# A change to a kernel

A Trainium2 kernel in raw Bass. Each change is traced through the code before it is run; then its result is given, and at the end why.

## The inputs

From the reference program:

~~~python
D_MODEL = 1024
BATCH = 1
SEQ = 256
DEPTH = 2
HEAD_DIM = 64
SWA_Q_HEADS = 8
SWA_KV_HEADS = 2
SWA_WINDOW = 128
SWA_BLOCK = 128
MOBA_HEADS = 8
MOBA_BLOCK = 256
MOBA_TOPK = 3
MOBA_Q_CHUNK = 128
GLA_HEADS = 4
GLA_DK = 64
GLA_DV = 128
GLA_GATE_RANK = 16
GLA_GATE_TEMP = 16.0
GLA_CHUNK = 64
N_BRANCH = 3
SWA_OUT_W = SWA_Q_HEADS * HEAD_DIM
MOBA_OUT_W = MOBA_HEADS * HEAD_DIM
GLA_OUT_W = GLA_HEADS * GLA_DV
D_FF = 2816
N_EXPERTS = 8
TOP_K = 2
D_FF_EXPERT = 1408
RMS_EPS = 1e-6
N_DENSE = (DEPTH + 1) // 2
N_MOE = DEPTH // 2
IN_WIDTHS = (SWA_Q_HEADS * HEAD_DIM, SWA_KV_HEADS * HEAD_DIM, SWA_KV_HEADS * HEAD_DIM,
             MOBA_HEADS * HEAD_DIM, MOBA_HEADS * HEAD_DIM, MOBA_HEADS * HEAD_DIM,
             GLA_HEADS * GLA_DK, GLA_HEADS * GLA_DK, GLA_HEADS * GLA_DV, GLA_HEADS * GLA_DV,
             GLA_GATE_RANK, N_BRANCH * D_MODEL)
IN_TOTAL = sum(IN_WIDTHS)
kernel_name = 'hybrid_swa_moba_gla_moe_block'
_drawn_inputs = setup_inputs
def setup_inputs(seed: int = 0) -> dict:
    key = jax.random.key(seed)
    ks = jax.random.split(key, 20)
    f32 = jnp.float32
    def nrm(k, shape, scale):
        return jax.random.normal(k, shape, f32) * scale
    def gain(k, shape):
        return 1.0 + 0.02 * jax.random.normal(k, shape, f32)
    return {
        'x': nrm(ks[0], (BATCH, SEQ, D_MODEL), 1.0),
        'norm1_g': gain(ks[1], (DEPTH, D_MODEL)),
        'w_in': nrm(ks[2], (DEPTH, D_MODEL, IN_TOTAL), D_MODEL ** -0.5),
        'swa_sinks': nrm(ks[3], (DEPTH, SWA_Q_HEADS), 0.5),
        'gla_w_gate': nrm(ks[4], (DEPTH, GLA_GATE_RANK, GLA_HEADS * GLA_DK), GLA_GATE_RANK ** -0.5),
        'gla_b_gate': nrm(ks[5], (DEPTH, GLA_HEADS * GLA_DK), 0.1),
        'gla_norm_g': gain(ks[6], (DEPTH, GLA_OUT_W)),
        'w_branch_a': nrm(ks[7], (DEPTH, SWA_OUT_W, D_MODEL), SWA_OUT_W ** -0.5),
        'w_branch_b': nrm(ks[8], (DEPTH, MOBA_OUT_W, D_MODEL), MOBA_OUT_W ** -0.5),
        'w_branch_c': nrm(ks[9], (DEPTH, GLA_OUT_W, D_MODEL), GLA_OUT_W ** -0.5),
        'w_o': nrm(ks[10], (DEPTH, D_MODEL, D_MODEL), D_MODEL ** -0.5),
        'norm2_g': gain(ks[11], (DEPTH, D_MODEL)),
        'ffn_w_gate': nrm(ks[12], (N_DENSE, D_MODEL, D_FF), D_MODEL ** -0.5),
        'ffn_w_up': nrm(ks[13], (N_DENSE, D_MODEL, D_FF), D_MODEL ** -0.5),
        'ffn_w_down': nrm(ks[14], (N_DENSE, D_FF, D_MODEL), D_FF ** -0.5),
        'moe_router': nrm(ks[15], (N_MOE, D_MODEL, N_EXPERTS), D_MODEL ** -0.5),
        'moe_w_gate': nrm(ks[16], (N_MOE, N_EXPERTS, D_MODEL, D_FF_EXPERT), D_MODEL ** -0.5),
        'moe_w_up': nrm(ks[17], (N_MOE, N_EXPERTS, D_MODEL, D_FF_EXPERT), D_MODEL ** -0.5),
        'moe_w_down': nrm(ks[18], (N_MOE, N_EXPERTS, D_FF_EXPERT, D_MODEL), D_FF_EXPERT ** -0.5),
        'final_norm_g': gain(ks[19], (D_MODEL,)),
    }
def setup_inputs(seed=0):
    import zlib
    import numpy as np
    out = dict(_drawn_inputs(seed))
    spreads = {}
    factors = {}
    for name, (base, spread) in spreads.items():
        noise = np.random.default_rng([zlib.crc32(name.encode()), seed]).standard_normal(out[name].shape)
        drawn = base * np.exp(spread * noise) if base else spread * noise
        out[name] = jnp.asarray(drawn.astype(out[name].dtype))
    for name, factor in factors.items():
        out[name] = (out[name] * factor).astype(out[name].dtype)
    return out
~~~

## The kernel

This version passes the check below. Parts that the changes do not touch are left out, as marked.

~~~python
from contextlib import ExitStack
import concourse.bass as bass
from concourse import mybir
F32 = mybir.dt.float32
F32R = mybir.dt.float32r
U32 = mybir.dt.uint32
I32 = mybir.dt.int32
ALU = mybir.AluOpType
ACT = mybir.ActivationFunctionType
AX = mybir.AxisListType
P = 128
T, D, LAYERS = 256, 1024, 2
# ... lines 13 to 21 left out
A0, B0, C0, G0 = 0, 768, 2304, 3856
SW = 386
SLABS = {
# ... lines 25 to 31 left out
    "B0": (B0, 384, [("f", 0, 2, "bq", 0), ("f", 2, 1, "bq", 2)]),
    "B1": (B0 + 384, 384, [("f", 0, 1, "bq", 3), ("f", 1, 2, "bk", 0)]),
    "B2": (B0 + 768, 256, [("f", 0, 2, "bk", 2)]),
    "B3": (B0 + 1024, 256, [("t", 0, 0, 256), ("t", 1, 0, 256)]),
    "B4": (B0 + 1280, 256, [("t", 0, 0, 256), ("t", 1, 0, 256)]),
# ... lines 37 to 40 left out
PIECES = {
# ... lines 42 to 44 left out
    "B3": [(0, 256, "bv", 0)],
    "B4": [(0, 256, "bv", 256)],
# ... lines 47 to 53 left out
def down_groups(tiles):
    head = (tiles - 2) % DK
    return [(0, head)] + [(k, DK) for k in range(head, tiles - 2, DK)] + [(tiles - 2, 2)]
GROUPS = down_groups(FT)
DOWN = [(g, h) for g in range(len(GROUPS) - 2) for h in range(2)] + [(g, h) for h in range(2) for g in (len(GROUPS) - 2, len(GROUPS) - 1)]
DOWN_END = {h: max(j for j, (_, hh) in enumerate(DOWN) if hh == h) for h in range(2)}
def hid_slab(k):
# ... lines 61 to 74 stand in the diff
BEHIND = {("C0", 0): 0, ("branch", 7): 0, ("branch", 8): 0, ("wof", 2): 1, ("down", DOWN_END[0]): 0, ("down", DOWN_END[1]): 0}
STEPS = {l: mixer_steps(l) + ([("norm2", 0)] + dense_steps() if l == 0 else [("xT", 0)]) for l in range(LAYERS)}
def sizes(step):
    name, i = step
    if name in SLABS:
        return 2, len(SLABS[name][2]), 0, 0
    if name in ("norm", "norm2"):
        return 0, 0, 2, 0
    if name == "xT":
        return 0, 0, ROW_BANKS, 0
    if name in ("avT", "z", "bT", "kdT"):
        return 0, 0, 1, 0
    if name in ("aT", "u", "oC"):
# ... lines 88 to 94 stand in the diff
    if name in ("wo", "wof", "gate", "up"):
        return 2, ((FCOLS if name in ("gate", "up") else OCOLS)[i][1] // P + 1) // 2, 0, 0
    assert name == "down"
    return 1, 4 if i == 0 else 0, 0, 0
FIRST = {}
_at = [0, 0, 0, 0]
for _l in range(LAYERS):
    for _s in STEPS[_l]:
        FIRST[_l, _s] = tuple(_at)
# ... lines 104 to 112 left out
def splits_before(l, step):
    n = FIRST[l, step][0] + LEAD
    return range(n + (step == ("up", 0)), min(n + BEHIND.get(step, sizes(step)[0]), UNITS0))
def split_at_norm(step):
    n = FIRST[0, ("up", 0)][0] + LEAD
    return range(n, n + (step == ("gate", 0)))
def splits_behind(l, step):
    n = FIRST[l, step][0] + LEAD
# ... lines 121 to 128 left out
BANKS = 4
HEAVY, LIGHT = 96, 64
OV = HEAVY - LIGHT
SLOTS = HEAVY + LIGHT
# ... lines 133 to 138 left out
OV_CUTS = (((0, 384, 0), (384, 320, 0)), ((0, 320, 64), (320, 384, 0)))
# ... lines 140 to 152 left out
def e_place(u):
    turn, at = (0, u) if u < 24 else (1, u - 24)
    if turn == 0 or at < 8:
        chunk, j, size = at // 8, at % 8, 2 * HALF_E
    else:
        chunk, j, size = 1 + (at - 8) // FET, (at - 8) % FET, D
# ... lines 159 to 167 left out
E_GROUP = [u // 4 for u in range(len(E_UNITS))]
E_GROUPS = E_GROUP[-1] + 1
LAST_UNIT = {}
for _l in range(LAYERS):
    for _s in STEPS[_l]:
        _u, _b, _, _ = sizes(_s)
        for _n in range(_b):
            _end = FIRST[_l, _s][0] + _u - 1 if _s[0] != "down" else FIRST[_l, ("down", DOWN_END[_n // 2])][0]
            LAST_UNIT[FIRST[_l, _s][1] + _n] = _end
# ... lines 177 to 194 left out
def starts(blocks):
    at, out = 0, {}
    for b in blocks:
        out[b] = at
        at += P * b[-3] * b[-1]
    return out
def build(nc, t):
    with ExitStack() as ctx:
# ... lines 203 to 205 left out
        def sem(name):
            return ctx.enter_context(nc.semaphore(name))
# ... lines 208 to 241 left out
        ident = sb("ident", [P])
# ... lines 243 to 261 left out
        xhat = sb("xhat", [TT, D])
# ... lines 263 to 284 left out
        pT = sb("pT", [4, 3 * P])
# ... lines 286 to 298 left out
        xT = xhat[:, :, :].rearrange("p a b -> p (a b)").rearrange("p (k c) -> p k c", k=KD)
# ... lines 300 to 302 left out
        weighed = pT[:, :, :].rearrange("p a b -> p (a b)").rearrange("p (a b) -> p a b", a=6)
# ... lines 304 to 321 left out
        ps = ctx.enter_context(nc.psum_tensor("ps", [P, 2 * BANKS, 512], F32))
        s_x = [sem(f"s_x{h}") for h in range(3)]
        s_first, first_hi, first_lo = sem("s_first"), sem("first_hi"), sem("first_lo")
        in_hi, in_lo, sq_done, sq_folded = sem("in_hi"), sem("in_lo"), sem("sq_done"), sem("sq_folded")
        rstd_ready, diag_ready = sem("rstd_ready"), sem("diag_ready")
        silu_done, prod_done, prod_hi, prod_lo = sem("silu_done"), sem("prod_done"), sem("prod_hi"), sem("prod_lo")
        s_gain, s_small = sem("s_gain"), sem("s_small")
        s_normg = sem("s_normg")
        normg_used = sem("normg_used")
        s_grow = sem("s_grow")
        loaded = [sem(f"loaded{i}") for i in range(RING)]
        loaded_e = [sem(f"loaded_e{i}") for i in range(len(E_UNITS) // 2)]
        hi_done, lo_done, w_used = sem("hi_done"), sem("lo_done"), sem("w_used")
        ident_ready, consts, aT_zero, wg_zero = sem("ident_ready"), sem("consts"), sem("aT_zero"), sem("wg_zero")
        pool_seq = sem("pool_seq")
        aux_done = sem("aux_done")
        proj_free = [sem(f"proj_free{i}") for i in range(BANKS)]
        aux_free = [sem(f"aux_free{i}") for i in range(BANKS)]
        part_hi = sem("part_hi")
        dseq, aseq = sem("dseq"), sem("aseq")
        sq_sum, mean_sq, root = sem("sq_sum"), sem("mean_sq"), sem("root")
# ... lines 343 to 349 stand in the diff
        h_hi_ready, h_lo_ready = sem("h_hi_ready"), sem("h_lo_ready")
        scale_known, scale_filled, scale_ready = sem("scale_known"), sem("scale_filled"), sem("scale_ready")
        route_ready = sem("route_ready")
        iters_ready, moe_zero, sel_ready, x_sum, x_rows = sem("iters_ready"), sem("moe_zero"), sem("sel_ready"), sem("x_sum"), sem("x_rows")
        e_used, xe_ready, xe_filled = sem("e_used"), sem("xe_ready"), sem("xe_filled")
        logits_done, logits_copied = sem("logits_done"), sem("logits_copied")
        hid_filled, sg_ready, hid_ready = sem("hid_filled"), sem("sg_ready"), sem("hid_ready")
        turn0_filled, turn0_read = sem("turn0_filled"), sem("turn0_read")
        turn1_filled, turn1_read = sem("turn1_filled"), sem("turn1_read")
        y_filled, y_hi_ready, y_split = sem("y_filled"), sem("y_hi_ready"), sem("y_split")
        added_filled, added = sem("added_filled"), sem("added")
        x_gain_ready, row_scale_ready = sem("x_gain_ready"), sem("row_scale_ready")
        out_ready, out_ready_a, s_out = sem("out_ready"), sem("out_ready_a"), sem("s_out")
# ... lines 363 to 369 left out
        def e_unit(u):
            _, _, _, k, _, c = E_UNITS[u]
            at, size = e_place(u)
            return e_ring[:, at:at + size].rearrange("p (k c) -> p k c", k=k)
        def proj_bank(n):
            return ps[:, n % BANKS, :]
        def aux_bank(n):
            return ps[:, BANKS + n % BANKS, :]
        def projected(eng, n):
            eng.wait_ge(w_used, LAST_UNIT[n] + 1)
        def aux_filled(eng, n):
            eng.wait_ge(aux_done, n + 1)
        def proj_read(eng, n):
            eng.wait_ge(proj_free[n % BANKS], n // BANKS + 1)
        def aux_read(eng, n):
            eng.wait_ge(aux_free[n % BANKS], n // BANKS + 1)
        def slab_read(eng, l, name):
            first = FIRST[l, (name, 0)][1]
# ... lines 388 to 396 left out
        def block_of(row, at, k, c):
            return row[at:at + P * k * c].rearrange("(p k c) -> p k c", p=P, k=k)
# ... lines 399 to 403 left out
        def _(sp):
# ... lines 405 to 419 left out
            early_at = FIRST[1, ("branch", 4)][0]
            for n, (src, k, w) in enumerate(static_units):
                if n == early_at:
                    sp.wait_ge(aux_done, FIRST[1, ("V3", 0)][2] + 2)
# ... lines 424 to 434 left out
                if n == FIRST[1, ("C4", 0)][0] + 1:
# ... lines 436 to 443 left out
            sp.wait_ge(aux_done, ROUTER_AUX + 1)
            for u in free_later["router"]:
                expert_load(u, (0, 1))
            sp.wait_ge(aux_done, ROUTER_AUX + 2)
# ... lines 448 to 454 left out
            with sp.Fori(1, iters) as i:
                experts = [sp.value_load(ids[0:1, bass.ds(i * 2 + e, 1)], min_val=0, max_val=NE - 1) for e in range(2)]
                for u in range(len(E_UNITS)):
                    at = E_GROUP[e_before(u)] + 1 - (E_GROUPS if u < 24 else 0)
                    sp.wait_ge(e_used, i * E_GROUPS + at)
# ... lines 460 to 465 left out
        def _(pool):
# ... lines 467 to 475 left out
            link(pool.memset(ident[:, :], 0.0))
            select(ident[:, :], ALU.not_equal, 0, [[-1, P]], 1.0, 1).then_inc(ident_ready, 1)
# ... lines 478 to 484 left out
            for b in range(2):
                for blk in (0, 2):
                    link(select(mask[:, b, blk * P:(blk + 1) * P], ALU.is_ge, 0, [[-1, P]], NEG, 1))
# ... lines 488 to 504 left out
            pool.wait_ge(w_used, FIRST[1, ("norm", 0)][0])
# ... lines 506 to 511 left out
            for at, r in enumerate(WANT):
                ins = pool.memset(want[:, at:at + 1], float(r))
# ... lines 514 to 519 left out
        def _(act):
# ... lines 521 to 525 left out
            def split_hi(n):
                k = unit_size(n)
                act.wait_ge(*load_of(n))
                act.activation(slot(n, "hi", k), slot(n, "raw", k), ACT.Copy).then_inc(hi_done, 1)
# ... lines 530 to 538 left out
            def exponentials(l, quad):
                act.wait_ge(q_max, 4 * l + quad + 1)
                sm = xhat[:, :, :].rearrange("p a b -> p (a b)")
                for h in range(4):
                    for tt in range(TT):
                        at, w = 3 * P * h + P * tt, P * (tt + 1)
                        ins = act.activation(sm[:, at:at + w], sm[:, at:at + w], ACT.Exp,
                                             bias=qm[:, h, tt:tt + 1], accum_out=ql[:, h, tt:tt + 1])
                if quad < 2:
                    ins = act.activation(qs[:, :, :], qs[:, :, :], ACT.Exp)
                ins.then_inc(q_exp, 1)
            def input_hi(m, k0, k1):
                for k in range(k0, k1):
                    c = GAIN_OF[m] * KD + k
                    act.activation(in_T(m)[0][:, k, :], xf[:, k, :], ACT.Copy, scale=gain[:, c:c + 1]).then_inc(in_hi, 1)
            def input_squares(k0, k1):
                act.activation(xT[:, k0:k1, :], xf[:, k0:k1, :], ACT.Square).then_inc(sq_done, 1)
            def y_high(l, s):
                k0, k1 = OCOLS[s][0] // P, sum(OCOLS[s]) // P
                act.wait_ge(y_ready, y_banks(l, s))
                act.activation(hT_hi[:, k0:k1, :], xT[:, k0:k1, :], ACT.Copy).then_inc(y_hi_done, 1)
            def rows_bank(s, tt):
                a = FIRST[1, ("xT", 0)][2] + min(2 * s + tt, ROW_BANKS - 1)
                w = OCOLS[s][1]
                aux_filled(act, a)
                return a, aux_bank(a)[:, tt * w:(tt + 1) * w] if s == 2 else aux_bank(a)[:, 0:w]
            def rows_hi(s, tt):
                _, bank = rows_bank(s, tt)
                act.activation(row_part(0, s, tt), bank, ACT.Copy).then_inc(h_hi_ready, 1)
# ... lines 568 to 572 left out
            def rows_out(s, tt):
                a, bank = rows_bank(s, tt)
                c0, w = OCOLS[s]
                ins = act.activation(x[:, tt, c0:c0 + w], bank, ACT.Copy).then_inc(x_rows, 1)
                if s < 2 or tt == 1:
                    act.wait_ge(x_rows, 2 * s + tt + 1)
                    act.sem_inc(aux_free[a % BANKS], 1)
            def slab_added(eng, s):
                first = FIRST[1, ("wo", s)][1]
# ... lines 582 to 584 left out
            for l in range(LAYERS):
                for step in STEPS[l]:
                    name, i = step
                    n, p, a, _ = FIRST[l, step]
# ... lines 589 to 592 left out
                    if name in SOFTMAX_IN:
                        exponentials(l, SOFTMAX_IN[name])
# ... lines 595 to 601 left out
                    if name == "norm" and l == 0:
# ... lines 603 to 607 left out
                        act.activation(slot(0, "hi", half), slot(0, "raw", half), ACT.Copy).then_inc(first_hi, 1)
# ... lines 609 to 613 left out
                        act.activation(slot(0, "hi", 2 * half)[:, half:], slot(0, "raw", 2 * half)[:, half:], ACT.Copy).then_inc(hi_done, 1)
# ... lines 615 to 618 left out
                        act.activation(slot(1, "hi", 2 * half)[:, 0:half], slot(1, "raw", 2 * half)[:, 0:half], ACT.Copy).then_inc(first_hi, 1)
                        input_hi(0, 6, 8)
                        act.activation(slot(1, "hi", 2 * half)[:, half:], slot(1, "raw", 2 * half)[:, half:], ACT.Copy).then_inc(hi_done, 1)
# ... lines 622 to 630 left out
                    elif name == "down" and i in DOWN_END.values():
                        h = DOWN[i][1]
                        d = FIRST[0, ("down", 0)][1] + 2 * h
# ... lines 634 to 640 left out
                    elif name == "xT":
# ... lines 642 to 644 left out
                        act.activation(ehid[:, 0:T], aux_bank(ROUTER_AUX)[:, 0:T], ACT.Copy).then_inc(logits_copied, 1)
# ... lines 646 to 651 left out
                    elif name in SLABS:
                        if name in ("G6", "G7", "G8"):
                            g = int(name[1]) - 1
                            first = 0 if name == "G6" else GATE_BLOCKS[g][0]
# ... lines 656 to 658 left out
                        for b, bank in enumerate(SLABS[name][2]):
# ... lines 660 to 663 left out
                            for c, w, dst, at in PIECES[name]:
                                func = ACT.Silu if dst == "cr" else ACT.Copy
                                ins = act.activation(buf[dst][:, tt, at:at + w], proj_bank(p + b)[:, c:c + w], func,
                                                     scale=nrm[:, 4, tt:tt + 1])
                            ins.then_inc(proj_free[(p + b) % BANKS], 1)
                    elif name == "avT":
                        aux_filled(act, a)
                        act.activation(buf["av"][:, :, :], aux_bank(a)[:, 0:T].rearrange("p (a b) -> p a b", a=TT), ACT.Copy
                                       ).then_inc(aux_free[a % BANKS], 1)
                    elif step == ("branch", 0):
                        slab_read(act, l, "G8")
# ... lines 675 to 678 left out
                    elif name == "z":
                        aux_filled(act, a)
# ... lines 681 to 688 left out
                        act.activation(gl_b[:, :, :], gl_b[:, :, :], ACT.Exp).then_inc(b_exp, 1)
                    elif name == "oC":
                        for par in range(2):
                            aux_filled(act, a + par)
                            for j in range(4):
                                ins = act.activation(oc[:, par, j * GDV:(j + 1) * GDV], aux_bank(a + par)[:, j * GDV:(j + 1) * GDV],
                                                     ACT.Square, accum_out=gn[:, 0, 4 * par + j:4 * par + j + 1])
# ... lines 696 to 705 stand in the diff
                            aux_filled(act, a + g)
                            if name == "oCT":
                                out, src = oT_hi[:, 2, 2 * g:2 * g + 2, :], aux_bank(a + g).rearrange("p (a b) -> p a b", a=2)
                            else:
                                out, src = oT_hi[:, br, 2 * (int(name[1]) % 2) + g, :], aux_bank(a + g)[:, 0:T]
                            act.activation(out, src, ACT.Copy).then_inc(part_hi, 1)
                    elif name == "wo" and i:
# ... lines 713 to 724 left out
                    elif name == "up":
                        c0, w = FCOLS[i]
                        act.wait_ge(prod_done, i + 1)
                        act.activation(hidT_hi[:, c0 // P:(c0 + w) // P, :], hu[:, 0:w // P, :], ACT.Copy).then_inc(prod_hi, 1)
# ... lines 729 to 731 left out
            def gathered(i):
                for g in range(3):
                    act.wait_ge(xe_filled, i * 3 + g + 1)
                    for k in range(3 * g, min(3 * g + 3, KD)):
                        at = (k - 3 * g) * SLOTS
                        ins = act.activation(xe[:, k, :], ps[:, 2 + g, at:at + SLOTS], ACT.Copy,
# ... lines 738 to 753 left out
            def weighted(h):
                act.activation(y_hi[:, h * HALF:(h + 1) * HALF], ps[:, 5 + h, :], ACT.Copy,
                               scale=slot_scale[:, 0:1]).then_inc(y_hi_ready, 1)
            def weighted_over():
                for h in range(2):
                    rows = slice(2 * OV * h, 2 * OV * (h + 1))
                    act.activation(y2[rows, h, :], ps[rows, 7, :], ACT.Copy, scale=slot_scale[rows, 2:3]).then_inc(y_hi_ready, 1)
# ... lines 761 to 782 left out
            act.activation(ehid[:, 0:HALF], ps[:, 6, :], ACT.Copy, scale=slot_scale[:, 0:1]).then_inc(y_hi_ready, 1)
# ... lines 784 to 788 left out
            for tt in range(TT):
                act.wait_ge(x_gain_ready, tt + 1)
                act.activation(out_rows[:, tt, 0:HALF], x_gain[:, tt, :], ACT.Copy, scale=nrm[:, 4, tt:tt + 1]).then_inc(out_ready_a, 1)
# ... lines 792 to 795 left out
        def _(dve):
# ... lines 797 to 824 left out
                rsqrt(nrm[:, 4, :], nrm[:, 3, :], nrm[:, 5, :], root, m + 1)
            def probabilities(l, quad):
                sm = quad_scores()
                dve.wait_ge(q_exp, 4 * l + quad + 1)
                if quad < 2:
                    link(dve.tensor_tensor(ql[:, :, :], ql[:, :, :], qs[:, :, :], ALU.add))
                link(dve.reciprocal(ql[:, :, :], ql[:, :, :]))
# ... lines 832 to 837 stand in the diff
                hi, lo = in_T(m)
                for k in range(k0, k1):
                    c = GAIN_OF[m] * KD + k
                    dve.wait_ge(in_hi, m * KD + k + 1)
                    dve.scalar_tensor_tensor(out=lo[:, k, :], in0=xf[:, k, :], scalar=gain[:, c:c + 1], in1=hi[:, k, :].bitcast(F32),
                                             op0=ALU.mult, op1=ALU.subtract).then_inc(in_lo, 1)
            def fold_squares(done, to, of, n, last=False):
                dve.wait_ge(sq_done, done)
                ins = dve.tensor_tensor(xT[:, to:to + n, :], xT[:, to:to + n, :], xT[:, of:of + n, :], ALU.add)
# ... lines 847 to 850 left out
            def token_scale(m, a):
                aux_filled(dve, a)
# ... lines 853 to 857 left out
                dve.tensor_scalar(diag[:, 0:P], ident[:, :], nrm[:, 4, 0:1], None, ALU.mult).then_inc(aux_free[a % BANKS], 1)
                dve.tensor_scalar(diag[:, P:T], ident[:, :], nrm[:, 4, 1:2], None, ALU.mult).then_inc(diag_ready, 1)
            def token_row(m, a):
                aux_filled(dve, a + 1)
                dve.tensor_copy(rs_ffn[:, :] if m == 1 else rs_mix, aux_bank(a + 1)[:, 0:T]).then_inc(aux_free[(a + 1) % BANKS], 1)
                aux_read(dve, a + 1)
# ... lines 864 to 888 left out
            for l in range(LAYERS):
                for step in STEPS[l]:
                    name, i = step
                    n, p, a, hi0 = FIRST[l, step]
                    for j, u in enumerate(splits_before(l, step)):
                        if name == "C4" and j == 1:
                            token_scale(2 * l, FIRST[l, ("norm", 0)][2])
                        split_lo(u)
                    if (l, step) in NORM_AT:
                        m, norm_step = NORM_AT[l, step]
                        if name != "C4":
                            token_scale(m, FIRST[l, norm_step][2])
                        for u in split_at_norm(step):
                            split_lo(u)
                        token_row(m, FIRST[l, norm_step][2])
# ... lines 904 to 937 left out
                    elif name in SLABS:
                        for b, bank in enumerate(SLABS[name][2]):
                            if bank[0] == "t":
                                continue
                            _, _, blocks, dst, at = bank
                            projected(dve, p + b)
                            rows = GRANK if bank[0] == "g" else P
                            dve.tensor_tensor(buf[dst][0:rows, at:at + blocks, :], bank_of(p + b, blocks)[0:rows],
                                              per_token(rs_mix, blocks)[0:rows], ALU.mult).then_inc(proj_free[(p + b) % BANKS], 1)
# ... lines 947 to 952 left out
                    elif name == "z":
                        dve.wait_ge(z_ln, l + 1)
                        dve.scalar_tensor_tensor(out=gl_g[:, :, :].rearrange("p a b -> p (a b)"), in0=aux_bank(a), scalar=0.0,
                                                 in1=gl_b[:, :, :].rearrange("p a b -> p (a b)"),
                                                 op0=ALU.min, op1=ALU.subtract).then_inc(aux_free[a % BANKS], 1)
                    elif name == "bT":
                        aux_filled(dve, a)
                        bb = gl_b[:, :, :].rearrange("p a b -> p (a b)")
                        dve.tensor_copy(bb, aux_bank(a)).then_inc(aux_free[a % BANKS], 1)
                        aux_read(dve, a)
# ... lines 963 to 975 left out
                    elif name == "kdT":
                        aux_filled(dve, a)
                        dve.tensor_copy(gl_g[:, :, :].rearrange("p a b -> p (a b)"), aux_bank(a)).then_inc(aux_free[a % BANKS], 1)
                    elif name == "aT":
                        for par in range(2):
                            aux_filled(dve, a + par)
                            dve.copy_predicated(aT[:, par, :, :], tri16[:, :].bitcast(U32).unsqueeze(1).broadcast_to([P, 4, P]),
                                                aux_bank(a + par).rearrange("p (a b) -> p a b", a=4)).then_inc(aux_free[(a + par) % BANKS], 1)
                    elif name == "u":
                        for g in range(2):
                            aux_filled(dve, a + g)
                        u02, u1 = aux_bank(a), aux_bank(a + 1)
                        link(dve.tensor_copy(state[:, 0, :, :].rearrange("p a b -> p (a b)"), u02[:, 0:2 * GDV]))
                        for c in (1, 2):
# ... lines 990 to 996 left out
                            ins.then_inc(aux_free[(a + 2 - c) % BANKS], 1)
                            aux_read(dve, a + 2 - c)
                    elif name == "oC":
# ... lines 1000 to 1003 left out
                        for par in range(2):
                            out = oc[:, :, :].rearrange("p t (b q d) -> p (t b) q d", b=2, q=2)[:, :, par, :]
                            dve.tensor_tensor(out, aux_bank(a + par).rearrange("p (j d) -> p j d", j=4),
                                              gn[:, 3, 4 * par:4 * par + 4].unsqueeze(2).broadcast_to([P, 4, GDV]),
                                              ALU.mult).then_inc(aux_free[(a + par) % BANKS], 1)
                            aux_read(dve, a + par)
                        dve.tensor_tensor(oc[:, :, :], oc[:, :, :], buf["cr"][:, :, :], ALU.mult).then_inc(oc_ready, 1)
                    elif name[0] == "S":
# ... lines 1012 to 1017 stand in the diff
                                                     in1=mask[:, quad // 2, :], op0=ALU.mult, op1=ALU.add
                                                     ).then_inc(aux_free[(a + h) % BANKS], 1)
                        aux_read(dve, a + 3)
                        dve.tensor_reduce(qm[:, :, 0:1], sm[:, :, 0:P], AX.X, ALU.max)
                        link(dve.tensor_reduce(qm[:, :, 1:2], sm[:, :, P:3 * P], AX.X, ALU.max))
                        if quad < 2:
                            if q == 0:
                                dve.wait_ge(s_small, 64)
                            s0 = SWA_H * l + 4 * quad
# ... lines 1027 to 1029 left out
                            dve.tensor_tensor(qs[:, :, :], qm[:, :, :], sk, ALU.add).then_inc(q_max, 1)
                        else:
                            dve.tensor_scalar(qm[:, :, :], qm[:, :, :], -1.0, None, ALU.mult).then_inc(q_max, 1)
                    elif name[0] == "V" or name == "oCT":
                        for g in range(2):
                            if name == "oCT":
# ... lines 1036 to 1040 left out
                            part_lo(out, src, hi, hi0 + g).then_inc(aux_free[(a + g) % BANKS], 1)
                    elif name == "branch":
# ... lines 1043 to 1050 left out
                        for n, j, m in bank_blocks(p, k1 - k0):
                            projected(dve, n)
                            gate, out, part = gates[:, KD * b + k0 + j:KD * b + k0 + j + m, :], xT[:, k0 + j:k0 + j + m, :], weighed[:, 3 * (i % 2) + j:3 * (i % 2) + j + m, :]
                            dve.tensor_tensor(part if b else out, bank_of(n, m), gate, ALU.mult).then_inc(proj_free[n % BANKS], 1)
# ... lines 1055 to 1059 left out
                    elif name == "wo":
                        k0, k1 = OCOLS[i][0] // P, sum(OCOLS[i]) // P
                        for at in ROWS_IN.get(i, ()):
                            rows_lo(*at)
                        for b, j, blocks in bank_blocks(p, k1 - k0):
                            projected(dve, b)
                            cols = slice(k0 + j, k0 + j + blocks)
                            dve.tensor_tensor(xT[:, cols, :], bank_of(b, blocks), xf[:, cols, :], ALU.add).then_inc(proj_free[b % BANKS], 1)
                    elif name == "xT":
                        rows_lo(1, 1)
                    elif name == "wof":
                        k0, k1 = OCOLS[i][0] // P, sum(OCOLS[i]) // P
                        for b, j, blocks in bank_blocks(p, k1 - k0):
                            projected(dve, b)
                            cols = slice(k0 + j, k0 + j + blocks)
                            dve.tensor_tensor(xf[:, cols, :], bank_of(b, blocks), xf[:, cols, :], ALU.add).then_inc(proj_free[b % BANKS], 1)
# ... lines 1076 to 1078 left out
                    elif name == "gate":
                        if i:
                            product_lo(i - 1)
                        for b, j, blocks in bank_blocks(p, FCOLS[i][1] // P):
                            projected(dve, b)
                            dve.tensor_tensor(sg[:, j:j + blocks, :], bank_of(b, blocks), per_token(rs_ffn[:, :], blocks), ALU.mult).then_inc(proj_free[b % BANKS], 1)
                    elif name == "up":
                        blocks = FCOLS[i][1] // P
                        for b, j, m in bank_blocks(p, blocks):
                            projected(dve, b)
                            dve.tensor_tensor(hu[:, j:j + m, :], bank_of(b, m), per_token(rs_ffn[:, :], m), ALU.mult).then_inc(proj_free[b % BANKS], 1)
# ... lines 1090 to 1092 left out
                    elif name == "down":
                        if i == 0:
                            product_lo(NF - 1)
                        if i in DOWN_END.values():
                            h = DOWN[i][1]
                            d = FIRST[0, ("down", 0)][1] + 2 * h
                            for g in range(2):
                                projected(dve, d + g)
                                cols = slice(4 * h + 2 * g, 4 * h + 2 * g + 2)
                                dve.tensor_tensor(xf[:, cols, :], bank_of(d + g, 2), xf[:, cols, :], ALU.add).then_inc(proj_free[(d + g) % BANKS], 1)
                            input_lo(2, 4 * h, 4 * h + 4)
                            if h:
# ... lines 1105 to 1110 stand in the diff
                dve.memset(spare[:, n:n + 1], 0.0).then_inc(y_split, 1)
            for n in range(2):
                dve.memset(spare[:, 3 + n:4 + n], 0.0).then_inc(turn1_read, 1)
            for n in range(4):
                dve.memset(spare[:, 5 + n:6 + n], 0.0).then_inc(added_filled, 1)
                dve.memset(spare[:, 9 + n:10 + n], 0.0).then_inc(added, 1)
            a = ROUTER_AUX
            pairs = [P, TT, NE, NE]
            aux_filled(dve, a)
            turned = aux_bank(a)[:, T:T + TT * P].rearrange("p (a g e) -> p a e g", a=TT, g=4)
            dve.tensor_reduce(lg[:, :, :].unsqueeze(3), turned[:, :, 0:NE, :], AX.X, ALU.add).then_inc(aux_free[a % BANKS], 1)
            aux_read(dve, a)
# ... lines 1123 to 1137 left out
            aux_filled(dve, a)
# ... lines 1139 to 1143 left out
            dve.tensor_copy(cnt, aux_bank(a)[:, TT * NE:(TT + 1) * NE]).then_inc(aux_free[a % BANKS], 1)
            aux_read(dve, a)
# ... lines 1146 to 1231 left out
            def scales(i):
                dve.wait_ge(scale_filled, i + 1)
                for rows, dst, at in ((slice(0, LIGHT), 0, 0), (slice(LIGHT, P), 0, 4), (slice(0, P), 2, 8)):
                    ins = dve.tensor_reduce(slot_scale[rows, dst:dst + 2].unsqueeze(2),
                                            ps[rows, 6, at:at + 4].rearrange("p (v s) -> p v s", s=2), AX.X, ALU.add)
# ... lines 1237 to 1320 left out
        def _(pe):
            def proj_take(n):
                if n >= BANKS:
                    pe.wait_ge(proj_free[n % BANKS], n // BANKS)
            def aux_take(n):
                if n >= BANKS:
                    pe.wait_ge(aux_free[n % BANKS], n // BANKS)
# ... lines 1328 to 1339 left out
            def keep_busy(bank, n):
                for _ in range(n):
                    plain(bank[:, 0:P], ident[:, :], ident[:, :])
            def slab_added(s):
                first = FIRST[1, ("wo", s)][1]
                for b, _, _ in bank_blocks(first, OCOLS[s][1] // P):
                    proj_read(pe, b)
            def token_rows(s):
                c0, w = OCOLS[s]
                slab_added(s)
                for tt in range(TT):
                    a = FIRST[1, ("xT", 0)][2] + min(2 * s + tt, ROW_BANKS - 1)
                    if s < 2 or tt == 0:
                        aux_take(a)
                    at = tt * w if s == 2 else 0
                    for k in range(w // P):
                        ins = pe.transpose(aux_bank(a)[:, at + k * P:at + (k + 1) * P], xT[:, c0 // P + k, tt * P:(tt + 1) * P], ident[:, :])
                    if s < 2 or tt == 1:
                        ins.then_inc(aux_done, 1)
# ... lines 1359 to 1363 left out
            def sum_squares(m, a):
                aux_take(a)
# ... lines 1366 to 1369 left out
                ins.then_inc(aux_done, 1)
            def spread_scale(m, a):
                if m == 0:
                    pe.wait_ge(consts, 1)
                aux_take(a + 1)
                pe.wait_ge(diag_ready, m + 1)
                plain(aux_bank(a + 1)[:, 0:T], ones[:, :].bitcast(F32), diag).then_inc(aux_done, 1)
            for l in range(LAYERS):
                for step in STEPS[l]:
                    name, i = step
                    n, p, a, _ = FIRST[l, step]
                    if name in SLABS:
                        _, w, banks = SLABS[name]
                        for kh in range(2):
# ... lines 1384 to 1388 left out
                            def bank_part(b, kk):
# ... lines 1390 to 1399 left out
                                for blk in range(blocks):
                                    c0 = (b0 + blk) * P + (GRANK if name == "C4" and bank[0] == "f" else 0)
                                    ins = feature_major(out[0:m, blk * T:(blk + 1) * T], hT_hi[:, k, :], hT_lo[:, k, :],
                                                        wh[:, kk, c0:c0 + m], wl[:, kk, c0:c0 + m],
                                                        k == 0 and blk == 0, k == KD - 1)
                                return ins
                            for kk in range(4):
# ... lines 1407 to 1412 left out
                                if (name, kh, kk) == ("C0", 0, 2):
                                    sum_squares(2 * l, FIRST[l, ("norm", 0)][2])
                                if (name, kh, kk) == ("C0", 1, 1):
                                    spread_scale(2 * l, FIRST[l, ("norm", 0)][2])
                            ins.then_inc(w_used, 1)
                    elif name == "z":
# ... lines 1419 to 1422 left out
                        aux_take(a)
                        for tt in range(TT):
                            ins = plain(aux_bank(a)[:, tt * T:(tt + 1) * T], buf["cg"][:, 0, tt * P:(tt + 1) * P], wg[:, l, :])
                        ins.then_inc(aux_done, 1)
                    elif name == "bT":
                        aux_read(pe, FIRST[l, ("z", 0)][2])
                        aux_take(a)
# ... lines 1430 to 1433 left out
                        ins.then_inc(aux_done, 1)
                    elif name == "kdT":
                        pe.wait_ge(gla_qk, l + 1)
                        aux_take(a)
                        for b in range(2):
                            for tt in range(TT):
                                ins = pe.transpose(aux_bank(a)[:, tt * T + b * P:tt * T + (b + 1) * P],
                                                   gl_d[:, b, tt * P:(tt + 1) * P], ident[:, :])
                        ins.then_inc(aux_done, 1)
                    elif name == "aT":
                        for par in range(2):
                            rows = slice(64 * par, 64 * par + 64)
                            aux_take(a + par)
# ... lines 1447 to 1450 left out
                            ins.then_inc(aux_done, 1)
                    elif name == "u":
                        aux_read(pe, FIRST[l, ("kdT", 0)][2])
                        for s in ("C1", "C2"):
                            slab_read(pe, l, s)
                        for g, cs in enumerate(((0, 2), (1,))):
                            aux_take(a + g)
                            for at, c in enumerate(cs):
                                rows = slice(64 * (c % 2), 64 * (c % 2) + 64)
                                for h in range(GH):
                                    half = slice(64 * (h % 2), 64 * (h % 2) + 64)
                                    col0 = (2 * at + h // 2) * GDV
                                    ins = plain(aux_bank(a + g)[half, col0:col0 + GDV], gl_g[rows, c // 2, h * GDK:(h + 1) * GDK],
                                                buf["cv"][rows, c // 2, h * GDV:(h + 1) * GDV])
                            ins.then_inc(aux_done, 1)
                    elif name == "oC":
                        for g in range(2):
                            aux_read(pe, FIRST[l, ("aT", 0)][2] + g)
                            aux_read(pe, FIRST[l, ("u", 0)][2] + g)
                        for par in range(2):
                            aux_take(a + par)
# ... lines 1472 to 1483 left out
                        for par in range(2):
                            from_state(par, 3, 1).then_inc(aux_done, 1)
                    elif name == "oCT":
                        pe.wait_ge(oc_ready, l + 1)
                        for g in range(2):
                            aux_take(a + g)
                            for hh in range(2):
                                for tt in range(TT):
                                    h = 2 * g + hh
                                    ins = pe.transpose(aux_bank(a + g)[:, hh * T + tt * P:hh * T + (tt + 1) * P],
                                                       oc[:, tt, h * GDV:(h + 1) * GDV], ident[:, :])
                            ins.then_inc(aux_done, 1)
                    elif name[0] == "S":
                        quad = int(name[1])
                        if quad == 0:
                            for s in ("A0", "A1"):
                                slab_read(pe, l, s)
                        if quad == 2:
                            for s in ("B0", "B1", "B2"):
                                slab_read(pe, l, s)
                        for hh in range(4):
                            h = 4 * (quad % 2) + hh
                            rows = slice(64 * (h % 2), 64 * (h % 2) + 64)
                            if quad < 2:
                                q, k = buf["aq"][rows, h // 2, :], buf["ak"][rows, 0, :]
                            else:
                                q, k = buf["bq"][rows, h // 2, :], buf["bk"][rows, h // 2, :]
# ... lines 1511 to 1525 stand in the diff
                            aux_read(pe, FIRST[l, ("avT", 0)][2])
# ... lines 1527 to 1534 stand in the diff
                                for hh in (2 * g, 2 * g + 1):
                                    h = 4 * (quad % 2) + hh
                                    v = buf["av"][:, tt, DH * (h % 2):DH * (h % 2) + DH] if quad < 2 else buf["bv"][:, tt, DH * h:DH * (h + 1)]
                                    keys = pT[:, hh, 0:T] if tt == 0 else pT[:, hh, T:3 * P]
                                    for d in range(0, DH, 32):
                                        rows = slice(64 * (hh % 2) + d, 64 * (hh % 2) + d + 32)
                                        ins = plain(aux_bank(a + g)[rows, tt * P:T], v[:, d:d + 32], keys, start=tt == 0, stop=tt == 1)
                            ins.then_inc(aux_done, 1)
                    elif name == "branch":
                        b = i // 3
                        blocks = OCOLS[i % 3][1] // P
                        if i % 3 == 0:
                            for s in (("V0", "V1"), ("V2", "V3"), ("oCT",))[b]:
                                for g in range(2):
                                    aux_read(pe, FIRST[l, (s, 0)][2] + g)
                        unit_ready(n)
                        wh, wl = unit(n, "hi", 4, blocks * P), unit(n, "lo", 4, blocks * P)
                        for k in range(4):
                            for blk in range(blocks):
                                if k == 0 and blk % 2 == 0:
                                    proj_take(p + blk // 2)
                                cols = slice(blk * P, (blk + 1) * P)
                                ins = feature_major(proj_bank(p + blk // 2)[:, (blk % 2) * T:(blk % 2 + 1) * T], oT_hi[:, b, k, :],
                                                    oT_lo[:, b, k, :], wh[:, k, cols], wl[:, k, cols], k == 0 and blk % 2 == 0, k == 3)
                        ins.then_inc(w_used, 1)
                    elif name == "avT":
                        slab_read(pe, l, "A1")
                        aux_take(a)
                        for tt in range(TT):
                            ins = pe.transpose(aux_bank(a)[:, tt * P:(tt + 1) * P], buf["avf"][:, 0, tt * P:(tt + 1) * P], ident[:, :])
                        ins.then_inc(aux_done, 1)
                    elif name in ("wo", "wof", "gate", "up"):
                        blocks = (FCOLS if name in ("gate", "up") else OCOLS)[i][1] // P
                        hi, lo = (h2_hi, h2_lo) if name in ("gate", "up") else (hT_hi, hT_lo)
                        for kh in range(2):
                            unit_ready(n + kh)
                            wh, wl = unit(n + kh, "hi", 4, blocks * P), unit(n + kh, "lo", 4, blocks * P)
                            for kk in range(4):
# ... lines 1573 to 1587 left out
                                if step == ("up", 0) and k == 1:
                                    sum_squares(1, FIRST[l, ("norm2", 0)][2])
                                if step == ("up", 0) and k == 5:
                                    spread_scale(1, FIRST[l, ("norm2", 0)][2])
                    elif name == "down":
                        d = FIRST[l, ("down", 0)][1]
# ... lines 1594 to 1614 left out
            def keep_hot(bank, n, w):
                for _ in range(n):
                    plain(bank[:, 0:w], ident[:, :], e_unit(0)[:, 0, 0:w])
            idle = proj_bank(FIRST[1, ("wo", 1)][1])
            pe.wait_ge(router_ready, 1)
            aux_take(a)
# ... lines 1621 to 1627 left out
            for tt in range(TT):
                ins = pe.transpose(aux_bank(a)[:, T + tt * P:T + (tt + 1) * P], ehid[:, tt * P:(tt + 1) * P], ident[:, :])
            ins.then_inc(aux_done, 1)
            keep_hot(idle, 4, 224)
            pe.wait_ge(picked_ready, 1)
            aux_take(a + 1)
# ... lines 1634 to 1638 left out
            plain(bank[:, 2 * NE:3 * NE], ones[:, :], picked[:, 1, :], start=False).then_inc(aux_done, 1)
            keep_hot(idle, 2, 256)
            def gather(first=False):
                for g in range(3):
                    if first:
                        pe.wait_ge(h_lo_ready, TT * (g + 1))
                    if first and g == 2:
                        aux_read(pe, ROUTER_AUX + 1)
# ... lines 1647 to 1664 left out
            def hidden(half, q, i):
# ... lines 1666 to 1686 left out
                for kk, k in enumerate(ks):
                    for w, s in sorted((OV_CUTS[half][s][1], s) for s in range(2)):
                        c0, _, at = OV_CUTS[half][s]
                        for kind in range(2):
                            g = 2 * kind + s
                            ins = plain(ps[g * OV:(g + 1) * OV, 4, at:at + w], xe[:, k, P:SLOTS],
# ... lines 1693 to 1701 left out
            def turn0(i):
# ... lines 1703 to 1705 left out
                for b in range(4):
                    ins = pe.transpose(ps[:, 5, b * P:(b + 1) * P], ehid[:, b * P:(b + 1) * P], ident[:, :])
                ins.then_inc(turn0_filled, 1)
                pe.transpose(ps[:, 6, 0:P], ehid[:, 4 * P:5 * P], ident[:, :])
                for j in range(3):
                    ins = pe.transpose(ps[:, 6, 256 + 64 * j:256 + 64 * (j + 1)], ehid2[0:2 * OV, j * P:(j + 1) * P],
                                       ident[0:2 * OV, 0:2 * OV])
# ... lines 1713 to 1854 left out
~~~

## The check

Each version is built for the chip and then run in the instruction-level simulator with its race detector on. The run must end, and the outputs must be finite and agree with the reference within bounds. A version can fail by a data race, a semaphore race, a deadlock, NaN or inf, wrong values, a read of memory that it has not written, or a refusal by the build. The simulator fills memory that was never written with NaN and refuses most reads of bytes that still belong to an earlier tile. The race detector takes semaphore waits and drains, with what follows from them, as order. Queue order serves between TensorE's matmuls and transposes, except in the row-tile case below; on another engine it does not order a compute instruction's write after an earlier compute instruction's read, whatever the distance. It also counts as data races, when nothing orders them, two engines on one PSUM bank and 32-partition quadrant, reads included; two matmuls from different row tiles of one tiling mode into one bank and quadrant; and two Pool instructions in which different Q7 cores both read or both write the same 16 partitions, the cores being counted from each operand's start partition. A wait on an engine's compute instruction covers its earlier compute instructions. Most reads of SBUF or PSUM bytes last written under another tensor's name are refused, padding included.

## Change 1, to the kernel above

~~~diff
--- before.py
+++ after.py
@@ -61,14 +61,15 @@
     return next(c for c, (c0, w) in enumerate(FCOLS) if c0 <= k * P < c0 + w)
 def mixer_steps(l):
     names = ["norm", "C4", "C0", "z", "C1", "bT", "C2"] + ["C3", "kdT", "aT", "A0", "u", "A1", "oC", "avT",
-             "B0", "S0", "B1", "B2", "B3", "P0", "S1", "V0", "oCT", "B4", "G1", "P1", "S2", "V1", "G2", "G3",
-             "P2", "S3", "V2", "G4", "G5", "P3", "G6", "V3", "G7", "G8"]
+             "B0", "S0", "B1", "B2", "B3", "S1", "V0", "oCT", "B4", "G1", "S2", "V1", "G2", "G3",
+             "S3", "V2", "G4", "G5", "G6", "V3", "G7", "G8"]
     out = [(n, 0) for n in names]
     out += [("branch", n) for n in range(9)]
     return out + [("wo" if l else "wof", s) for s in range(3)]
 def dense_steps():
     return [(n, c) for c in range(NF) for n in ("gate", "up")] + [("down", j) for j in range(len(DOWN))]
 SOFTMAX_IN = {"B1": 0, "B4": 1, "G2": 2, "G4": 3}
+TURN_IN = {"B2": 0, "G1": 1, "G3": 2, "G5": 3}
 LAST_BANKS = ((2, 3), (0, 1))
 ROW_BANKS = 5
 ROWS_IN = {1: ((0, 0),), 2: ((0, 1), (1, 0)), 3: ((1, 1), (2, 0), (2, 1))}
@@ -88,7 +89,7 @@
         return 0, 0, 2, 0
     if name == "oCT" or name[0] == "V":
         return 0, 0, 2, 2
-    if name[0] in "SP":
+    if name[0] == "S":
         return 0, 0, 4, 0
     if name == "branch":
         return 1, (OCOLS[i % 3][1] // P + 1) // 2, 0, 0
@@ -343,7 +344,7 @@
         z_ln, b_ready, b_exp, gla_qk = sem("z_ln"), sem("b_ready"), sem("b_exp"), sem("gla_qk")
         gn_sum, gn_mean, gn_root, oc_ready = sem("gn_sum"), sem("gn_mean"), sem("gn_root"), sem("oc_ready")
         state_ready = sem("state_ready")
-        q_max, q_exp, q_prob = sem("q_max"), sem("q_exp"), sem("q_prob")
+        q_max, q_exp, q_prob, prob_turned = sem("q_max"), sem("q_exp"), sem("q_prob"), sem("prob_turned")
         y_ready, y_hi_done, y_lo_done, gates_done = sem("y_ready"), sem("y_hi_done"), sem("y_lo_done"), sem("gates_done")
         router_ready, picked_ready, diff_ready, e_ready = (
             sem("router_ready"), sem("picked_ready"), sem("diff_ready"), sem("e_ready"))
@@ -696,10 +697,6 @@
                         ins.then_inc(gn_sum, 1)
                         act.wait_ge(gn_mean, l + 1)
                         act.activation(gn[:, 3, :], gn[:, 1, :], ACT.Sqrt).then_inc(gn_root, 1)
-                    elif name[0] == "P":
-                        for h in range(4):
-                            aux_filled(act, a + h)
-                            act.activation(pT[:, h, :], aux_bank(a + h)[:, 0:3 * P], ACT.Copy).then_inc(aux_free[(a + h) % BANKS], 1)
                     elif name[0] == "V" or name == "oCT":
                         br = 2 if name == "oCT" else int(name[1]) // 2
                         for g in range(2):
@@ -832,6 +829,16 @@
                 dve.tensor_tensor(sm[:, :, 0:P], sm[:, :, 0:P], ql[:, :, 0:1].broadcast_to([P, 4, P]), ALU.mult)
                 dve.tensor_tensor(sm[:, :, P:3 * P], sm[:, :, P:3 * P], ql[:, :, 1:2].broadcast_to([P, 4, 2 * P]),
                                   ALU.mult).then_inc(q_prob, 1)
+            def turn_probabilities(l, quad, h0):
+                of = quad_scores()[:, h0:h0 + 2, :].rearrange("p h (b c) -> p (h b) c", c=P)
+                to = pT[:, h0:h0 + 2, :].rearrange("p h (b c) -> p (h b) c", c=P)
+                dve.wait_ge(q_prob, 4 * l + quad + 1)
+                if quad:
+                    aux_filled(dve, FIRST[l, (f"V{quad - 1}", 0)][2] + 1)
+                for a in range(0, P, 32):
+                    for b in range(0, P, 32):
+                        ins = dve.transpose(to[a:a + 32, :, b:b + 32], of[b:b + 32, :, a:a + 32])
+                ins.then_inc(prob_turned, 1)
             def quad_scores():
                 return xhat[:, :, :].rearrange("p a b -> p (a b)")[:, 0:12 * P].rearrange("p (h c) -> p h c", h=4)
             def input_lo(m, k0, k1):
@@ -1012,6 +1019,8 @@
                         quad = int(name[1])
                         q = 4 * l + quad
                         sm = quad_scores()
+                        if quad:
+                            dve.wait_ge(prob_turned, 8 * l + 2 * quad)
                         for h in range(4):
                             aux_filled(dve, a + h)
                             dve.scalar_tensor_tensor(out=sm[:, h, :], in0=aux_bank(a + h)[:, 0:3 * P], scalar=DH ** -0.5,
@@ -1105,6 +1114,9 @@
                                 fold_squares(SQ_DONE[2] - 1, 0, 2, 2)
                     if name in SOFTMAX_IN:
                         probabilities(l, SOFTMAX_IN[name])
+                        turn_probabilities(l, SOFTMAX_IN[name], 0)
+                    if name in TURN_IN:
+                        turn_probabilities(l, TURN_IN[name], 2)
                     for u in splits_behind(l, step):
                         split_lo(u)
             for n in range(3):
@@ -1511,15 +1523,6 @@
                             aux_take(a + hh)
                             plain(aux_bank(a + hh)[:, 0:P], q[:, 0:P], k[:, 0:P])
                             plain(aux_bank(a + hh)[:, P:3 * P], q[:, P:T], k).then_inc(aux_done, 1)
-                    elif name[0] == "P":
-                        pe.wait_ge(q_prob, 4 * l + int(name[1]) + 1)
-                        for hh in range(4):
-                            aux_take(a + hh)
-                            for blk in range(3):
-                                at = (3 * hh + blk) * P
-                                sm = xhat[:, :, :].rearrange("p a b -> p (a b)")
-                                ins = pe.transpose(aux_bank(a + hh)[:, blk * P:(blk + 1) * P], sm[:, at:at + P], ident[:, :])
-                            ins.then_inc(aux_done, 1)
                     elif name[0] == "V":
                         quad = int(name[1])
                         if quad < 2:
@@ -1527,8 +1530,7 @@
                         else:
                             for s in ("B3", "B4"):
                                 slab_read(pe, l, s)
-                        for g in range(4):
-                            aux_read(pe, FIRST[l, ("P" + name[1], 0)][2] + g)
+                        pe.wait_ge(prob_turned, 8 * l + 2 * quad + 2)
                         for g in range(2):
                             aux_take(a + g)
                             for tt in range(TT):
~~~

### Trace

1. Hunks in order.
- `mixer_steps` loses P0 to P3, and `TURN_IN` is added.
- `sizes` gives four aux banks to names beginning with S only.
- Semaphore `prob_turned` is added.
- ACT loses the PSUM-to-`pT` copies.
- DVE gains `turn_probabilities`, which reads `xhat` and writes `pT`.
- DVE S steps gain a wait on `prob_turned`.
- The DVE step tail calls the turn for h0 = 0 and h0 = 2.
- PE loses the P transposes with their `q_prob` wait.
- PE V steps trade four `aux_read` waits for one wait on `prob_turned`.

2. Aux numbering. Aux banks per layer before S0 are norm 2, z 1, bT 1, kdT 1, aT 2, u 2, oC 2, avT 1, which is 12. Then S0 is 12–15, S1 16–19, V0 20–21, oCT 22–23, S2 24–27, V1 28–29, S3 30–33, V2 34–35, V3 36–37. `FIRST` is rebuilt from `STEPS`, so each index is taken, filled and freed once. Sixteen banks vanish per layer, a multiple of `BANKS = 4`, so later indices keep their physical bank. The expert part's fixed uses such as `ps[:, 5, ...]` therefore meet the same neighbours. A left-out line naming a P step cannot be checked.

3. Does the block transpose give the same matrix? The old PE code made `pT[k, h, blk*P+q] = sm[q, h, blk*P+k]`. The new views have shape [128, 6, 128]: the h stride of 384 and the blk stride of 128 merge into stride 128 with count 6. For a = 0, b = 0 the operands are `to[0:32, :, 0:32]` and `of[0:32, :, 0:32]`. For a = 32, b = 64 they are `to[32:64, :, 64:96]` and `of[64:96, :, 32:64]`, so `to[32+i, j, 64+k] = of[64+k, j, 32+i]`. The last trip is a = b = 96. Sixteen calls cover all of 128 × 128 for six blocks. The Trainium skill says the Vector transpose works on independent 32×32 blocks, and swapping a and b in the addresses supplies the outer transpose. The values match.

4. Operand legality. Both shapes are [32, 6, 32], with free size 192, a multiple of 32. Partitions start at 0, 32, 64 or 96. Both operands are in SBUF, and `pT` and `xhat` are declared alike with no dtype given. There is one tensor input, so the rule on two SBUF inputs in different quadrants does not bite. The Trainium skill does not state a dtype limit for this transpose; that remains a small build risk. `quad_scores` is defined below its caller but only called later, which Python accepts.

5. Are the probabilities complete when the turn reads them? `probabilities` ends with `.then_inc(q_prob, 1)`, and the turn does `dve.wait_ge(q_prob, 4 * l + quad + 1)`. For l = 0, quad 0 it needs 1; for l = 1, quad 3 it needs 8. The counted instruction covers the tensor_tensor before it. A same-engine read after a write needs this wait, and it is present.

6. Semaphore counts. Each quad makes two increments, so a layer makes eight. DVE order gives B1 (quad 0, h0 0), B2 (h0 2), S1 waiting for 2; B4, G1, S2 waiting for 4; G2, G3, S3 waiting for 6; G4, G5. In layer 1 the S1 wait is 10 and the last V3 wait is 16. The only incrementing engine is DVE, in a fixed order, so a different increment cannot satisfy a wait early.

7. Overwriting `xhat`. S1 writes `sm` after DVE transposes read it, and DVE queue order does not protect a write after a read. `dve.wait_ge(prob_turned, 8 * l + 2 * quad)` precedes the write loop and covers both halves. After quad 3 the next writer is branch 0, with `out` in `xT`, an alias of `xhat`. That write follows `projected(dve, n)`, a wait on `w_used` from PE's branch matmuls. PE issued them after V3, which waited for `prob_turned` 8l + 8. The order therefore passes from the transposes through PE back to DVE. ACT's `exponentials` for the next quad waits on `q_max`, made after S has waited.

8. Overwriting `pT`. Quad 1 begins turning in B4 and rewrites the `pT` that V0 reads. `aux_filled(dve, FIRST[l, ("V0", 0)][2] + 1)` asks for `aux_done` 22 in layer 0, reached by V0's second bank; both of V0's groups precede it. Quads 2 and 3 wait for V1 and V2 likewise. Quad 0 has no such wait: in layer 0 no earlier reader is visible. In layer 1, V3 of layer 0 finished long before, because DVE has since waited on PE's later projections.

9. `weighed` also lies in `pT`. Branch 3 onwards writes it after `projected`, and its PE matmuls follow V3, so V3's reads are done. Its last readers in layer 0 sit in left-out lines; `y_high` waits on `y_ready` before making `hT_hi`, which the PE wof step consumes, and DVE's wof `projected` comes back from there. The visible chain fits, though the line that increments `y_ready` is not printed.

10. PE's reads of `pT`. V0 waits for 2, V1 for 4, V2 for 6, V3 for 8 in layer 0, each being both halves of its quad. The removed `aux_read` waits covered ACT's copies from P's banks into `pT`, which no longer exist. V's banks have their own `aux_take`: V0's bank 20 waits for `aux_free[0]` at 5, given by DVE's read of bank 16 in S1.

11. Could the engines block each other? DVE's quad 1 turn in B4 waits for PE's V0. PE's V0 needs `prob_turned` 2 from DVE's B2 and frees from DVE's S1, both earlier on DVE. ACT's V0 copy precedes its B4 `exponentials`, and V0 does not need those. Quad 2 in G2 waits for V1; V1 needs 4, set at G1, and S2's frees. Quad 3 in G4 waits for V2, which needs 6, set at G3. No cycle appears. Removed P steps carried zero weight units, so the printed `splits_before` ranges are unaffected.

12. Small statistics. `ql` is rewritten by ACT for quad 1 after `q_max`, which DVE raises after it has waited on quad 0's `q_prob`. `qm` is rewritten by DVE in S1 after quad 0's `q_exp` wait. Both are ordered without PE's old `q_prob` wait.

13. Weighing: no fault follows from the printed lines. The riskiest new access is the DVE write of `pT` for quad 1 against PE's V0 reads, closed by `aux_filled(dve, FIRST[l, (f"V{quad - 1}", 0)][2] + 1)`. Residual risk is the builder's view of the three-dimensional transpose and left-out references. The forecast is that this version passes.

Verdict before the run: it passes the check (chance of passing: 82 in 100).

### Result

The version passed the check. It also gave the right result on a Trainium2 chip.

## Why change 1 passed

A near version failed with a data race:

~~~text
RaceCondition: Single-core race (core 0)
WRITE(xhat) without proper synchronization with prior op READ(xhat) which is DVE instruction #112, but this WRITE is only synchronized with DVE instructions through #109.
Prior Instruction I-2114 : DVE StreamTranspose wait:S[q_prob]>=1 out=[dt.float32@pT_set+768:[[1536, 32], [128, 6], [1, 32]]] in=[dt.float32@xhat_set+768:[[2048, 32], [128, 6], [1, 32]]] 
[cut]
~~~

From that version to this one:

~~~diff
--- before.py
+++ after.py
@@ -1020,4 +1020,6 @@
                         q = 4 * l + quad
                         sm = quad_scores()
+                        if quad:
+                            dve.wait_ge(prob_turned, 8 * l + 2 * quad)
                         for h in range(4):
                             aux_filled(dve, a + h)
~~~

The weak place is `xhat`. `quad_scores()` is one buffer for all quads, and `turn_probabilities` now reads it on DVE. S1 then rewrites it on DVE. The check does not let queue order on that engine put a write after an earlier read, whatever the distance; that rule comes from the check's text, and the message bears it out.

In the earlier kernel PE read `xhat` in P0. S1's score matmuls followed P0 on PE, so `aux_filled(dve, a + h)` before each S1 write also covered those reads. Moving the reads to DVE removes that protection.

The new line is `dve.wait_ge(prob_turned, 8 * l + 2 * quad)`. Each quad increments `prob_turned` twice, eight times a layer, so S1 of layer 0 waits for 2 and S1 of layer 1 for 10: both halves of quad 0.

The near version lacks only this wait. Its message names the read: I-2114, a DVE StreamTranspose at `xhat_set+768`, which is `h0 = 2` (2 × 384), waiting for `q_prob` 1, so quad 0. The write is synchronized only through DVE #109, short of #112. It is likely S1's `scalar_tensor_tensor` into `sm`; the cut message does not name it. The near version was not run on a chip as far as the printed results show.

The trace in hindsight. The forecast was right. Step 7 decided it: it refused DVE queue order for a write after a read and closed the place with the `prob_turned` wait, exactly the line the near version lacks. Step 6's counts (2, 4, 6, then 10 and 16) and step 8's 22 hold when recounted. Step 13 ranked the `pT` write riskiest; the run showed the `xhat` rewrite to be a place that fails without its wait. The pass settles step 4's doubt about the transpose's dtype: the message prints `dt.float32`, and the kernel built. Steps 2 and 9 leaned on left-out lines, among them any that name a P step and the increment of `y_ready`.

To carry over. When reads of a reused SBUF buffer move from TensorE to DVE, look for what orders the next DVE write after them: a wait on TensorE that covered the old reads need not cover all the new ones, so the write needs an explicit drain of DVE or a wait that covers the last of the new reads: on the new reader's own semaphore with the full count, on a later compute instruction of that engine, or a chain of waits that follows from it, as V3's wait gives branch 0 in step 7.
